# A change to a kernel

A Trainium2 kernel in Tile. Each change is traced through the code before it is run; then its result is given, and at the end why.

## The inputs

From the reference program:

~~~python
D_MODEL = 1024
BATCH = 1
SEQ = 512
DEPTH = 1
HEAD_DIM = 64
A_HEADS = 6
A_BRANCHES = ((128, 1), (512, 4), (2048, 16))
B_HEADS = 4
B_KEY_DIM = 32
B_VAL_DIM = 64
B_GATE_RANK = 16
B_GATE_TAU = 16.0
B_CHUNK = 16
C_HEADS = 6
C_BLOCK = 256
C_TOPK = 3
C_QCHUNK = 16
REL_BUCKETS = 32
REL_MAX_DIST = 2048
D_FF = 4 * D_MODEL
EPS = 1e-6
NEG_INF = -1e30
A_WIDTH = A_HEADS * HEAD_DIM
B_QK = B_HEADS * B_KEY_DIM
B_WIDTH = B_HEADS * B_VAL_DIM
C_WIDTH = C_HEADS * HEAD_DIM
MIX_WIDTH = A_WIDTH + B_WIDTH + C_WIDTH
IN_SIZES = (A_WIDTH, A_WIDTH, A_WIDTH, B_QK, B_QK, B_WIDTH, B_WIDTH, B_GATE_RANK, C_WIDTH, C_WIDTH, C_WIDTH)
IN_WIDTH = sum(IN_SIZES)
kernel_name = "hybrid_dilated_gla_moba_block"
_drawn_inputs = setup_inputs
def setup_inputs(seed: int = 0) -> dict:
    key = jax.random.key(seed)
    ks = jax.random.split(key, 14)
    f32 = jnp.float32
    nrm = lambda k, shape, s: (jax.random.normal(k, shape, f32) * s)
    return {
        "x": nrm(ks[0], (BATCH, SEQ, D_MODEL), 1.0),
        "norm1_w": 1.0 + nrm(ks[1], (DEPTH, D_MODEL), 0.02),
        "w_in": nrm(ks[2], (DEPTH, D_MODEL, IN_WIDTH), D_MODEL ** -0.5),
        "gla_w_a2": nrm(ks[3], (DEPTH, B_GATE_RANK, B_QK), B_GATE_RANK ** -0.5),
        "gla_b_a": nrm(ks[4], (DEPTH, B_QK), 0.1),
        "gla_norm_w": 1.0 + nrm(ks[5], (DEPTH, B_WIDTH), 0.02),
        "w_out": nrm(ks[6], (DEPTH, MIX_WIDTH, D_MODEL), MIX_WIDTH ** -0.5),
        "norm2_w": 1.0 + nrm(ks[7], (DEPTH, D_MODEL), 0.02),
        "w_ff1": nrm(ks[8], (DEPTH, D_MODEL, D_FF), D_MODEL ** -0.5),
        "w_ff2": nrm(ks[9], (DEPTH, D_FF, D_MODEL), D_FF ** -0.5),
        "rel_bias": nrm(ks[10], (REL_BUCKETS, A_HEADS + C_HEADS), 0.2),
        "final_norm_w": 1.0 + nrm(ks[11], (D_MODEL,), 0.02),
    }
def setup_inputs(seed=0):
    import zlib
    import numpy as np
    out = dict(_drawn_inputs(seed))
    spreads = {}
    factors = {'norm1_w': 3.58,
     'gla_b_a': 4.015,
     'gla_norm_w': 8.0,
     'norm2_w': 10.307,
     'final_norm_w': 8.026,
     'rel_bias': 3.944}
    for name, (base, spread) in spreads.items():
        noise = np.random.default_rng([zlib.crc32(name.encode()), seed]).standard_normal(out[name].shape)
        drawn = base * np.exp(spread * noise) if base else spread * noise
        out[name] = __import__('jax').numpy.asarray(drawn.astype(out[name].dtype))
    for name, factor in factors.items():
        out[name] = (out[name] * factor).astype(out[name].dtype)
    return out
~~~

## The kernel

This version passes the check below. Parts that the changes do not touch are left out, as marked.

~~~python
import math
from contextlib import ExitStack
import numpy as np
import concourse.bass as bass
import concourse.tile as tile
from concourse import mybir
from concourse._compat import with_exitstack
F32 = mybir.dt.float32
F32R = mybir.dt.float32r
I32 = mybir.dt.int32
AF = mybir.ActivationFunctionType
OP = mybir.AluOpType
AX = mybir.AxisListType
S = 512
D = 1024
KT = D // 128
NT = S // 128
NB = S // 128
EPS = 1e-6
BIG = 1e30
LEVELS = (64, 32, 16, 8, 4, 2, 1)
KBS = ((2,), (1, 3), (0,))
KO = (0, 1, 3, 4, 2, 5, 6, 7)
TAU = 1.0 / 16.0
LC, LT, LW, LN, WARM = 1.0, 0.5, 1.0, 0.0, 9
BIGS, SLOTS, WPAIRS, SCRATCH = 43, 22, 5, 2048
NC = 5
# ... lines 28 to 38 stand in the diff
    def __init__(self, eng, method, args, kw):
        self.eng, self.method, self.args, self.kw = eng, method, args, kw
        self.out = args[0]
        self.part = 128 if method == "dma_start" else args[0].shape[0]
        outs = [args[0]]
        inner = [a for a in list(args[1:]) + [v for k, v in kw.items() if k != "accum_out"] if isinstance(a, bass.AP)]
        if kw.get("accum_op") is not None:
            inner.append(args[0])
        if kw.get("accum_out") is not None:
            outs.append(kw["accum_out"])
        if method == "tensor_tensor_reduce":
            outs.append(inner.pop())
        self.outs = [part_name(o) for o in outs]
        self.ins = [part_name(a) for a in inner]
        n = 1
        for c in args[0].shape[1:]:
            n *= c
        if eng == "tensor":
            wide, long = inner[-1].dtype == F32, max(n, 250) / 2400
            if method != "matmul":
                self.cost = 0.109
            elif wide and inner[-1].shape[0] == 32:
                self.cost = 0.061
            elif wide:
                self.cost = n / 1200 if args[0].shape[0] == 64 else 0.002 + max(n / 600, 0.21)
            else:
                self.cost = 0.0135 + long
        elif eng == "scalar":
            few = sum(a.shape[-1] == 1 and n > 4 for a in inner) + ("accum_out" in kw)
            self.cost = 0.09 + n / 1200 + 0.093 * few
        elif eng == "vector":
# ... lines 70 to 73 left out
            rate = 2.1 if method == "tensor_tensor_scan" or method == "copy_predicated" and args[0].shape[-1] < 4 else rate
            self.cost = 0.075 + n * rate / 1000 + 0.06 * sum(a.shape[-1] == 1 and n > 4 for a in inner)
        elif eng == "gpsimd":
            self.cost = 0.15 + n * (0.9 if method == "memset" else 2.1) / 1000
        if method == "dma_start":
            self.cost = 0.06 if eng != "gpsimd" else 1.0 if "accum_op" in kw else 0.6
            self.size = 4 * n * args[0].shape[0] * (2 if "accum_op" in kw else 1)
# ... lines 81 to 89 left out
PE, ACT, DVE, POOL, SP = (Engine(n) for n in ("tensor", "scalar", "vector", "gpsimd", "sync"))
class Plan:
    LAT = 0.12
    def __init__(self, nc, resources):
        self.nc = nc
        self.part = dict(scalar=128, vector=128)
        self.clock = dict(tensor=0.0, scalar=0.0, vector=0.0, gpsimd=0.0, sync=0.0, dge=0.0, dma=0.0)
        self.ready = {}
        self.done = {}
        self.free = {k: [0.0] * n for k, n in resources.items()}
        self.streams = []
        self.now = 0.0
    def spawn(self, gen, prio=0):
        self.streams.append(dict(gen=gen, prio=prio, item=None, at=self.now, sent=None, n=len(self.streams)))
    def fire(self, key, t=None):
        self.done[key] = self.now if t is None else t
    def give(self, res):
        self.free[res].append(self.now)
    def start(self, op, at):
        shift = 0.12 * (op.eng in self.part and min(op.part, self.part[op.eng]) < 128)
        return max([self.clock[op.eng] + shift, at] + [self.ready.get(n, 0.0) for n in op.ins])
    def issue(self, op, at):
# ... lines 112 to 116 left out
        if op.method == "dma_start":
            self.clock["dge"] = max(self.clock["dge"], t) + 0.47
            self.clock["dma"] = max(self.clock["dma"], self.clock["dge"] + 0.65) + op.size / 360e3 * (1 + 0.3 * ("turn" in op.outs[0] + op.ins[0]))
            end = self.clock["dma"] + (ZL if op.outs[0][:2] == "zt" else 3.0 if op.outs[0][:2] == "wl" else 0.9 if op.eng != "gpsimd" or "accum_op" in op.kw else PL)
        for n in op.outs:
            self.ready[n] = max(self.ready.get(n, 0.0), end + self.LAT)
        return end
    def best(self, st):
        def end(o):
            return self.start(o, st["at"]) + o.cost + st["item"].late.get(o.eng, 0.0)
        return min(st["item"].ops, key=end) if isinstance(st["item"], Any) else st["item"]
    def run(self):
        while self.streams:
            cand, moved = None, False
            for st in list(self.streams):
                while True:
                    if st["item"] is None:
                        try:
                            moved = True
                            self.now = st["sent"] if st["sent"] is not None else st["at"]
# ... lines 137 to 141 left out
                    if isinstance(it, tuple):
# ... lines 143 to 145 left out
                        elif kind == "wait":
# ... lines 147 to 156 left out
                        continue
# ... lines 158 to 160 left out
                    if cand is None or (t, st["prio"], st["n"]) < cand[:3]:
                        cand = (t, st["prio"], st["n"], st, o)
                    break
            if cand is None:
                if moved:
                    continue
# ... lines 167 to 169 left out
            t, _, _, st, o = cand
# ... lines 171 to 175 left out
def hybrid_block_kernel(ctx: ExitStack, tc: tile.TileContext, x0_d, xT_d, x_d, w0_d, wv_d, wqk_d, w1_d, w2_d,
# ... lines 177 to 184 left out
    BANKS = dict(mm=2, s=2, pt=2, o=1, g=1)
    plan = Plan(nc, dict(BANKS, raw=3, w=WPAIRS, big=BIGS, raw1=9, raw2=8, part=5, lev=4, cnt=1, few=1))
    spawn, fire, give = plan.spawn, plan.fire, plan.give
    late = dict(copy=LC, tt=LT)
    def slot(name, dt=F32, shape=(128, 512)):
        return sp.tile(list(shape), dt, name=name, tag="slot", bufs=SLOTS)
    def big(name, dt=F32, shape=(128, 1024)):
        return wp.tile(list(shape), dt, name=name, tag="big", bufs=BIGS)
    def small(name, shape):
        return sp.tile(list(shape), F32, name=name, tag="small_" + "_".join(map(str, shape)), bufs=16 if shape[1] <= 2 else 8 if shape[1] == 4 else 3)
    def bank(tag, name):
        return ps.tile([128, 512], F32, name=name, tag=tag, bufs=BANKS[tag])
    def f32(ap):
        return ap.bitcast(F32)
    def copy(out, src):
        return Any(ACT.activation(out, src, AF.Copy), DVE.tensor_copy(out, src), late=dict(vector=late["copy"]))
    def tt(out, a, b, op, dve=None):
        return Any(DVE.tensor_tensor(out, a, b, op=op), POOL.tensor_tensor(out, a, b, op=op),
                   late=dict(vector=late["tt"] if dve is None else dve))
# ... lines 204 to 226 left out
    for _ in range(2):
# ... lines 228 to 234 left out
    for _ in range(8):
# ... lines 236 to 240 left out
    def piece(key, src, n=1024):
        pieces.append((key, src, n))
    def fetch():
        for key, src, n in pieces[1:]:
# ... lines 245 to 256 left out
            raw = raws[key] = big("wraw")
            yield SP.dma_start(raw[:, :n], src)
            fire(("raw", key))
    def parts(key, src, n=1024, dram=None):
# ... lines 261 to 263 left out
        hi = big("wh", F32R)
        lo = big("wl", F32R)
# ... lines 266 to 281 left out
        yield POOL.dma_start(lo, dram, accum_op=OP.add)
# ... lines 283 to 287 left out
    def cut():
        for key, src, n in pieces:
            if key[0] in ("x", "x3"):
                continue
            yield ("wait", ("raw", key))
# ... lines 293 to 342 left out
    def sums1(u):
# ... lines 344 to 352 left out
        if u < 2:
            yield ("wait", ("yr", 2, 1) if u == 0 else ("yr", 1, 1))
# ... lines 355 to 364 left out
        yield DVE.tensor_tensor(a21, a11, a21, op=OP.add)
        fire(("B1", u, 4))
        yield DVE.tensor_tensor(a11, s1, a11, op=OP.add)
        fire(("B1", u, 2))
        yield ("wait", ("cut1", u, 3))
        yield DVE.tensor_tensor(a12, a12, a11, op=OP.add)
# ... lines 371 to 375 left out
        for _ in range((0, 0, 1, 1, 1, 1, 1)[n] if u == 0 else (0, 0, 1, 0, 1, 2, 1)[n]):
            give("big")
        for _ in range((0, 0, 1, 1, 1, 1, 1)[n] if u == 0 else (0, 0, 0, 0, 1, 2, 1)[n]):
            give("raw1")
    quads = {}
    def fetch2():
        yield ("wait", ("cut1", 1, 3))
        for c in range(1, NC):
            last = c == NC - 1
            B[c] = {}
            for ns, q in (((0,), (0, 0)), ((4, 2) if last else (4, 2, 6), (1, 1)), ((1,), (1, 0)), ((6,), (1, 1)), ((3,), (0, 1)), ((5,), (1, 1))):
                if ns == (6,) and not last:
                    continue
                ts = []
# ... lines 390 to 402 left out
    def sums2(c, ns):
        def added(ts, q):
            for ip in range(2):
                yield POOL.dma_start(ts[ip], w2_d[c, q[0], q[1], ip], accum_op=OP.add)
        ts = B[c][ns[0]]
# ... lines 408 to 446 left out
        for ip in range(2):
# ... lines 448 to 451 left out
        for ip in range(2):
# ... lines 453 to 458 left out
        for ip in range(2):
# ... lines 460 to 463 left out
        for ip in range(2):
# ... lines 465 to 468 left out
    B = {}
# ... lines 470 to 497 left out
    def scaled_x(k):
        if k == 0:
# ... lines 500 to 505 left out
            yield ("wait", ("wh", ("0", 0)))
# ... lines 507 to 516 left out
        yield ACT.activation(xh[k], xT[k], AF.Copy, scale=nw[:, 0, k:k + 1])
# ... lines 518 to 525 left out
        yield DVE.tensor_tensor(ssx, ssx, sq, op=OP.add)
        fire(("ssx", k))
    def newton(y, m, t):
        yield DVE.tensor_tensor(t, y, y, op=OP.mult)
        yield DVE.scalar_tensor_tensor(t, t, -0.5, m, op0=OP.mult, op1=OP.mult)
        yield DVE.scalar_tensor_tensor(y, t, 1.5, y, op0=OP.add, op1=OP.mult)
    def rsqrt(y, m, t):
        yield ACT.activation(y, m, AF.Ln)
        yield ACT.activation(y, y, AF.Exp, scale=-0.5)
# ... lines 535 to 545 left out
        yield POOL.dma_start(gw, bass.AP(tensor=gw_d.tensor, offset=gw_d.offset, ap=[[0, 128], [1, 256]]))
# ... lines 547 to 568 left out
        yield DVE.tensor_tensor(dl, diag, f32(dh), op=OP.subtract)
# ... lines 570 to 573 left out
        yield [PE.matmul(rps, ones, d, start=(d is dh), stop=(d is dl)) for d in (dh, dl)]
# ... lines 575 to 605 left out
    hs = [{} for _ in range(NC)]
    def halves(c, f):
        j, ip, i = f // 4, f // 2 % 2, f % 2
        if (j, ip) not in hs[c]:
# ... lines 610 to 614 left out
    def mix_out(k, src, res, p=None):
# ... lines 616 to 633 left out
    def first():
        for k in range(KT):
            yield ("wait", ("xh", k) if k else "xh00")
            yield ("wait", ("wh", ("0", k)))
            wh, wl = loaded.pop(("0", k))
# ... lines 639 to 653 left out
    def gla():
# ... lines 655 to 672 left out
        yield PE.matmul(zps, wa2, alT, start=True, stop=True)
        ab = slot("ab")
        la = slot("la")
        yield ACT.activation(ab, zps, AF.Abs, bias=bav)
        yield DVE.tensor_scalar(la, zps, bav, 0.0, op0=OP.add, op1=OP.min)
# ... lines 678 to 680 left out
        yield DVE.tensor_tensor(kB, acc_k, R, op=OP.mult)
# ... lines 682 to 685 left out
        yield ACT.activation(ab, ab, AF.Exp, scale=-1.0)
        yield ACT.activation(ab, ab, AF.Ln, bias=1.0)
        yield DVE.tensor_tensor(la, la, ab, op=OP.subtract)
        b = slot("b")
        yield DVE.tensor_tensor_scan(b, smask, la, 0.0, op0=OP.mult, op1=OP.add)
        fire("b")
        attn = []
        for _ in range(2):
# ... lines 694 to 701 left out
        for l0 in range(0, len(LEVELS), 2):
# ... lines 703 to 718 left out
            if len(pair) == 1:
# ... lines 720 to 726 left out
                ops += [PE.matmul(up, kend[:, n * 128:(n + 1) * 128], vB[n // 2][:, n % 2, :], start=(n % 2 == 0), stop=True,
                                  skip_group_check=True) for n, up in enumerate(ups)]
# ... lines 729 to 770 left out
        for _ in range(3):
# ... lines 772 to 816 left out
        yield ACT.activation(ek, ek, AF.Exp, scale=TAU)
        yield DVE.tensor_tensor(ek, kB, ek, op=OP.mult)
# ... lines 819 to 821 left out
        yield ACT.activation(eq, b, AF.Exp, scale=TAU)
        yield DVE.tensor_tensor(eq, qB, eq, op=OP.mult)
        qk = slot("qk")
        yield DVE.tensor_tensor(qk, qB, kB, op=OP.mult)
# ... lines 826 to 840 left out
    def attention(e):
# ... lines 842 to 846 left out
        for p in range(6):
# ... lines 848 to 884 left out
            for kbs in KBS:
# ... lines 886 to 888 left out
                pt = bank("pt", "ptp")
# ... lines 890 to 899 left out
    def values():
        for ps_ in ((0, 1), (2, 3), (4, 5)):
# ... lines 902 to 914 left out
            for p, po in zip(ps_, pos):
# ... lines 916 to 923 left out
                for kbs in () if p in XP else KBS:
                    th = [st.pop(("th", p, e, kbs))[0] for e in range(2)]
                    n = 0
                    for kb in kbs:
                        w_ = slice(n, n + 512 - 128 * kb)
                        n = w_.stop
                        for e in range(2):
# ... lines 931 to 933 left out
                            ops.append(PE.matmul(po[rows, 128 * kb:], v, th[e][:, w_], start=(kb == 2), stop=(kb == 0),
                                                 skip_group_check=True))
# ... lines 936 to 945 left out
        yield ACT.activation(P, P, AF.Exp, bias=mn, scale=-1.0, accum_out=z[:, key[2]:key[2] + 1])
# ... lines 947 to 963 left out
    def moved(p, e, P):
# ... lines 965 to 973 left out
        both = ("turned", p) in plan.done
# ... lines 975 to 1001 left out
    def dense(acc, w, ah, al, first, last, ks=range(8), cols=slice(0, 512), k0=0):
        wh, wl = w
        ks = list(ks)
        for i, k in enumerate(ks):
            w_ = slice((k0 + i) * 128, (k0 + i + 1) * 128)
            yield [PE.matmul(acc, ww[:, w_], xx[:, cols], start=(first and i + j == 0),
                             stop=(last and i == len(ks) - 1 and j == 2))
                   for j, (ww, xx) in enumerate(((wh, ah[k]), (wh, al[k]), (wl, ah[k])))]
    def v_out(g, t, acc):
        n = 512 if g else 256
        v = vS[g, t] = vT[(g, t - t % 2) if g else (0, 0)][:, t % (2 if g else 4)]
        yield ACT.activation(v, acc[:, :n], AF.Copy, scale=rstd[:, t:t + 1])
        fire(("v", g, t))
        if not g:
            sg, rg = (x[:, t % 2] for x in gates[t // 2])
            yield ACT.activation(rg, acc[:, n:], AF.Copy, scale=nrstd[:, t:t + 1])
        give("mm")
# ... lines 1019 to 1021 left out
        yield [DVE.tensor_scalar(sg, rg, 80.0, None, op0=OP.min), DVE.tensor_tensor(rg, rg, gw, op=OP.mult)]
# ... lines 1023 to 1025 left out
    def v_proj(g):
        if not gates:
            gates.extend(tuple(slot(x, shape=(128, 2, 256)) for x in ("sg", "rg")) for _ in range(2))
        hl = []
        for c in range(4):
            yield ("wait", ("w", ("v", g, c)))
            hl.append(loaded.pop(("v", g, c)))
        for t in range(NT):
            yield ("take", "mm")
            acc = bank("mm", "vps")
            ts = slice(t * 128, (t + 1) * 128)
            for k in range(KT):
                wh, wl = hl[k // 2]
                w_ = slice((k % 2) * 512, (k % 2) * 512 + 512)
                yield [PE.matmul(acc, xx[:, ts], ww[:, w_], start=(k + j == 0), stop=(k == 7 and j == 2))
                       for j, (xx, ww) in enumerate(((xh[k], wh), (xl[k], wh), (xh[k], wl)))]
# ... lines 1042 to 1051 left out
            if t % (2 if g else 4) == 0:
                yield ("take", "big")
                vT[g, t] = big("v", shape=(128, 2, 512) if g else (128, 4, 256))
                if t:
                    fire("vT")
            spawn(v_out(g, t, acc), 0.5)
    def q_out(p, acc):
        yield ("wait", "R")
        tq = slot("tq")
        rv = bass.AP(tensor=acc.tensor, offset=acc.offset + 127, ap=[acc.ap[0], [128, NB], [-1, 128]])
        yield DVE.tensor_tensor(tq.rearrange("p (n l) -> p n l", l=128), rv,
                                Rn8.rearrange("p (n l) -> p n l", l=128), op=OP.mult)
        give("mm")
# ... lines 1065 to 1070 left out
        yield DVE.tensor_tensor(q2[0][64:128], tq[0:64], f32(q2[0][0:64]), op=OP.subtract)
        yield DVE.tensor_tensor(q2[1][0:64], tq[64:128], f32(q2[1][64:128]), op=OP.subtract)
        fire(("q", p))
    def k_out(p, acc):
        tk = slot("tk")
        yield DVE.tensor_tensor(tk, acc, R, op=OP.mult)
        give("mm")
# ... lines 1078 to 1087 left out
        yield DVE.tensor_tensor(kl[0][0:64], tk[0:64], f32(k2[0][0:64]), op=OP.subtract)
        yield DVE.tensor_tensor(kl[1][64:128], tk[64:128], f32(k2[1][64:128]), op=OP.subtract)
# ... lines 1090 to 1092 left out
    klz = [big("klz", F32R, (128, 2, 512)) for _ in range(3)]
    klz = [[k[:, e] for e in range(2)] for k in klz]
    for _ in range(3):
        plan.free["big"].pop()
    def qk_proj(p):
        for i, out in enumerate((q_out, k_out)):
            yield ("wait", ("w", ("qk", p, i)))
            yield ("take", "mm")
            acc = bank("mm", "qkps")
            yield from dense(acc, loaded.pop(("qk", p, i)), xh, xl, True, True)
            give_w()
            spawn(out(p, acc), 0.5)
    gates = []
    def gate(i):
# ... lines 1107 to 1109 left out
        y, d = (slot(x, shape=(128, 2, 256)) for x in ("y", "d"))
        yield ACT.activation(sg, sg, AF.Exp)
        yield ACT.activation(y, sg, AF.Ln, bias=1.0)
        yield ACT.activation(y, y, AF.Exp, scale=-1.0)
        yield [DVE.scalar_tensor_tensor(d, sg, 1.0, y, op0=OP.add, op1=OP.mult),
               DVE.scalar_tensor_tensor(d, d, -2.0, y, op0=OP.add, op1=OP.mult),
               DVE.tensor_tensor(rg, d, rg, op=OP.mult)]
        G.append(rg.rearrange("p t c -> p (t c)"))
# ... lines 1118 to 1120 left out
    yq = {}
    ssq = {}
    def square_sum(t, half):
        q = small("ssq", (128, 1))
        yield ACT.activation(slot("junk"), x3[t, half], AF.Square, accum_out=q)
        if t in ssq:
            yield DVE.scalar_tensor_tensor(ssq[t], q, 1.0 / D, ssq[t], op0=OP.mult, op1=OP.add)
            fire(("ssq", t))
        else:
            ssq[t] = small("m", (128, 1))
            yield DVE.tensor_scalar(ssq[t], q, 1.0 / D, EPS, op0=OP.mult, op1=OP.add)
    def inv_rms(t):
# ... lines 1133 to 1137 left out
        yield DVE.scalar_tensor_tensor(tmp, y, m, y, op0=OP.mult, op1=OP.mult)
        yield DVE.scalar_tensor_tensor(y, tmp, -3.0, y, op0=OP.add, op1=OP.mult)
        st["inv", t] = y
    def x2_out(t, half):
        both = t in ssq
        yield from square_sum(t, half)
        if both:
# ... lines 1145 to 1147 left out
            y0 = [slot("y0") for _ in range(2)]
            yield [DVE.scalar_tensor_tensor(y0[hf], x3[t, hf], y, st["nw2"][:, hf * 512:hf * 512 + 512], op0=OP.mult, op1=OP.mult)
                   for hf in range(2)]
            scaled.append(t)
            if len(scaled) == NT:
                give("big")
            for hf in range(2):
                spawn(y_out(t, hf, y0[hf]), 0)
    def load_nw():
        yield ("wait", ("values", 4))
        yield ("take", "big")
        st["nw2"] = t = big("nw2")
        yield SP.dma_start(t, bass.AP(tensor=nw2_d.tensor, offset=nw2_d.offset, ap=[[0, 128], [1, 1024]]))
        yield ACT.activation(t, t, AF.Copy, scale=-0.5)
        nc.scalar.preload_act_table_set("abs_reciprocal_sqrt_and_small")
        plan.clock["scalar"] += 1.3
        fire("nw2")
    scaled = []
    def y_out(t, half, y0):
        r = (("pt", "pt"), ("o", "g"))[t % 2][half]
        yield ("take", r)
        pt = bank(r, "yps")
# ... lines 1170 to 1206 stand in the diff
                yield ("wait", ("y", t, half))
            U[n] = yq[half, j][:2]
            fire(("U", n))
        yield ("wait", ("yq", 1, 0))
        for q in ((0, 0, 1), (3, 1, 1), (5, 1, 0)):
            spawn(whole(*q), 2)
        for t in range(2):
            yield ("wait", ("yr", t, 0))
        r11, r12, r21, r22 = (yq[q][-1] for q in ((0, 1), (0, 0), (1, 1), (1, 0)))
        yield ("take", "big")
        t1 = big("yt", shape=(128, 4, 256))
        yield DVE.tensor_tensor(t1, r12, r11, op=OP.subtract)
        give("big")
        yield from split(1, t1)
        for t in range(2):
            yield ("wait", ("yr", t, 1))
        yield DVE.tensor_tensor(t1, r22, t1, op=OP.subtract)
        yield from split(2, t1)
        yield DVE.tensor_tensor(r22, r12, r22, op=OP.subtract)
        give("big")
        yield from split(4, r22)
        give("big")
        yield DVE.tensor_tensor(r21, r21, t1, op=OP.subtract)
# ... lines 1230 to 1233 left out
    def square(h, key):
        yield Any(ACT.activation(h, h, AF.Square), DVE.tensor_tensor(h, h, h, op=OP.mult), late=dict(vector=1.0))
        fire(("hq", *key))
    def a_parts(c):
        def new(name, dt=F32):
            return slot(name, dt, (128, 2, 256))
        def split(n, src, sign=1):
            for ip in range(2):
                yield ("take", "part")
                hi, lo = new("Ah", F32R), new("Al", F32R)
                if sign > 0:
                    yield ACT.activation(hi, src[ip], AF.Copy)
                    yield DVE.tensor_tensor(lo, src[ip], f32(hi), op=OP.subtract)
                else:
                    yield ACT.activation(hi, src[ip], AF.Copy, scale=-1.0)
                    yield DVE.scalar_tensor_tensor(lo, src[ip], -1.0, f32(hi), op0=OP.mult, op1=OP.subtract)
                A[c, n, ip] = (hi, lo)
                fire(("A", c, n, ip))
        def quad(j, half):
            return [hs[c][j, ip][:, half] for ip in range(2)]
# ... lines 1254 to 1260 left out
        def ready(j, half):
            for ip in range(2):
                if c:
                    yield ("wait", ("hq", c, j, ip, half))
# ... lines 1265 to 1283 left out
        s3 = yield from made("s3", q00, q01, OP.subtract)
# ... lines 1285 to 1297 left out
        s1 = yield from made("s1", q01, q11, OP.subtract if c else OP.add)
        s2 = yield from made("s2", s1, q00, OP.subtract)
# ... lines 1300 to 1305 left out
        if not c:
            yield from split(1, q10)
            s4 = yield from made("s4", q10, s2, OP.subtract)
        else:
# ... lines 1310 to 1312 left out
            for ip in range(2):
                yield DVE.scalar_tensor_tensor(s4[ip], q10[ip], -1.0, s2[ip], op0=OP.mult, op1=OP.subtract)
# ... lines 1315 to 1321 left out
    def tag(c, b):
        return (dict(X="mm", Y="s", W="s") if not c else dict(X="s", Y="mm", W="pt") if c < NC - 1 else dict(X="s", Y="pt", W="mm"))[b]
    def add(c, i, q, accs, cols=(slice(0, 512),)):
        n, b_, _, targets = products(c)[i]
        for blk, half, sign in targets:
            t = 2 * blk + q
            if not c:
                yield ("wait", ("x3", t, half))
            if c == NC - 1 and n != 5:
                yield ("prio", 1.3 + i + 2 * (n == 4))
            if c and n == 0:
                yield ("take", tag(c, "Y"))
                bks[c]["Y", q] = [bank(tag(c, "Y"), "f2Y")]
                yield ACT.activation(bks[c]["Y", q][0], accs[0], AF.Copy)
                continue
            for acc, cs in zip(accs, cols):
                a, x = acc[:, :cs.stop - cs.start], x3[t, half][:, cs]
                yield DVE.tensor_tensor(x, a, x, op=OP.add) if sign > 0 else DVE.tensor_tensor(x, x, a, op=OP.subtract)
            if c in (0, NC - 1) and not any((blk, half) == g[:2] for p in products(c)[i + 1:] for g in p[3]):
                if not c:
                    spawn(x2_out(t, half), 0)
                else:
                    spawn(square_sum(t, half), 0)
                    spawn(weighted(t, half), 9)
        if not any(p[1] == b_ and not p[2] for p in products(c)[i + 1:]):
            give(tag(c, b_))
        fire(("add", c, b_, q))
    def tail(bk):
        ys = {}
        def total(t, acc, cs=slice(0, 512)):
            yield DVE.tensor_tensor(x3[t, 1][:, cs], x3[t, 1][:, cs], acc, op=OP.subtract)
        def squares(t, cs=slice(0, 512)):
            q = st["q", t] = small("ssq", (128, 1))
            yield ACT.activation(slot("junk")[:, cs], x3[t, 1][:, cs], AF.Square, accum_out=q)
        def mean(t):
            yield DVE.scalar_tensor_tensor(ssq[t], st.pop(("q", t)), 1.0 / D, ssq[t], op0=OP.mult, op1=OP.add)
# ... lines 1358 to 1360 left out
        def root(t):
            y, tmp = ys[t], small("tmp", (128, 1))
            yield DVE.scalar_tensor_tensor(tmp, y, ssq[t], y, op0=OP.mult, op1=OP.mult)
            yield DVE.scalar_tensor_tensor(y, tmp, -3.0, y, op0=OP.add, op1=OP.mult)
        def rows(t):
            return slice(t * 128, (t + 1) * 128)
        def second(t, cs=slice(0, 512), src=None):
            n, fs = cs.stop - cs.start, slice(512 + cs.start, 512 + cs.stop)
            of = slot("of")[:, :n]
            x_, f_ = (x3[t, 1][:, cs], fw[:, fs]) if src is None else (src, st["fwn"])
            yield DVE.scalar_tensor_tensor(of, x_, ys[t], f_, op0=OP.mult, op1=OP.mult)
            yield SP.dma_start(out_d[rows(t), fs], of)
        def first_half(t, eng, dma=SP):
            xw = st.pop(("xw", t))
            yield (ACT.activation(xw, xw, AF.Copy, scale=ys[t]) if eng is ACT else
                   eng.tensor_scalar(xw, xw, ys[t], None, op0=OP.mult))
            yield dma.dma_start(out_d[rows(t), :512], xw)
        c, one, two = NC - 1, slice(0, 256), slice(256, 512)
        yield ("wait", ("sum", c, 3, 0, 0))
        X = [bk["X", q][0] for q in range(2)]
        yield from total(2, X[0])
        fire(("add", c, "X", 0))
# ... lines 1383 to 1387 left out
        yield from total(3, X[1])
        yield from total(1, X[1][:, two], two)
        fire(("add", c, "X", 1))
        yield from squares(3)
        yield ("wait", "f2V")
        V = bk["X", 1][1][:, one]
        yield ACT.activation(V, x3[1, 1][:, two], AF.Copy, scale=-1.0)
# ... lines 1395 to 1401 left out
        yield from total(0, X[0])
# ... lines 1403 to 1408 left out
        yield from total(1, X[1][:, one], one)
# ... lines 1410 to 1417 left out
        yield ACT.activation(slot("junk")[:, one], V, AF.Square, scale=D ** -0.5, accum_out=q)
        yield DVE.tensor_tensor(ssq[1], q, ssq[1], op=OP.add)
        yield from estimate(1)
        yield from root(1)
        yield from second(1, two, V)
        yield ("wait", ("xw", 0))
        yield from first_half(0, ACT)
        yield ("wait", ("xw", 1))
        yield from first_half(1, ACT, ACT)
        yield from second(1, one)
    def weighted(t, half):
        yield ("wait", "fw")
        yield ("wait", ("w", ("2", NC - 1, 5, 1)))
        if "last w" not in st:
            st["last w"] = small("lw", (128, 1))
            yield POOL.tensor_copy(st["last w"], f32(loaded["2", NC - 1, 5, 1][1][:, :1]))
        st["xw", t] = xw = slot("xw")
        yield POOL.tensor_tensor(xw, x3[t, half], fw[:, half * 512:half * 512 + 512], op=OP.mult)
        fire(("xw", t))
    fw = None
    def load_fw():
        nonlocal fw
        yield ("wait", ("cut2", NC - 1, 1))
        yield ("take", "big")
        fw = big("fw")
        yield SP.dma_start(fw, bass.AP(tensor=fw_d.tensor, offset=fw_d.offset, ap=[[0, 128], [1, 1024]]))
        yield ACT.activation(fw, fw, AF.Copy, scale=-0.5)
# ... lines 1445 to 1453 stand in the diff
                if (j, ip) not in hs[c]:
                    yield ("take", "big")
                    hs[c][j, ip] = big("h", F32, (128, 2, 2, 256))
                h = hs[c][j, ip][:, half].rearrange("p a b -> p (a b)")
                if part is None:
                    yield ACT.activation(h, acc, AF.Relu)
                else:
                    yield DVE.tensor_tensor(h, acc, part, op=OP.add if ip or not half else OP.subtract)
                if r:
                    give(r)
                else:
                    fire(("uy", u, n))
                if part is not None:
# ... lines 1467 to 1478 stand in the diff
                yield ACT.activation(t, bk["Z" if n == 1 and not u else "VWV"[n]], AF.Copy)
                fire(("uy", u, n))
                if not u and n == 1:
                    give(tag1(u, "Z"))
                if not u and n == 2:
                    yield ("wait", ("uy", u, 1))
                    yield DVE.tensor_tensor(t, t, kept[1], op=OP.add)
                    yield from total(0, 0, bk["W"], t, tag1(u, "W"))
            elif n == 3:
                yield ("wait", ("uy", u, 0))
                yield from total(0, 1, bk["X"], kept.get(0), tag1(u, "X"))
            elif n == 4:
                yield from total(1, 0, bk["V"], kept[1], None)
            elif n == 5:
                yield from total(0, 0, bk["W"], kept[2], tag1(u, "W"))
            else:
                yield from total(1, 1, bk["V"], None, tag1(u, "V"))
        def units(u):
            bks, kepts = ({u: {}, u + 1: {}} for _ in range(2))
            for u, n in paired(u):
                bk, kept = bks[u], kepts[u]
                b_, new, after = (("V", True, None), ("W", True, None), ("V", False, 0), ("X", True, None),
                                  ("V", False, 2), ("W", False, 1), ("V", False, 4))[n]
                if not u and b_ == "W":
                    b_, new, after = ("W" if n == 5 else "Z"), True, None
                yield ("wait", ("w", ("1", u, n)))
                yield ("wait", ("U", n))
                if n == 3 and u > 1:
# ... lines 1507 to 1525 stand in the diff
            yield from units(u)
            if u == 6:
                for _ in range(6):
                    give("part")
            yield from ff2(u // 2 + 1)
    bks = {}
    def ff2(c):
            bk = bks[c] = {}
            if c == NC - 1:
                spawn(tail(bk), -3)
            for o, (n, b_, new, _) in enumerate(products(c)):
                if c and n == 1:
                    new = False
                for q in range(2):
                    if new:
                        yield ("take", tag(c, b_))
                        bk[b_, q] = [bank(tag(c, b_), "f2" + b_)]
                end = c == NC - 1 and n in (2, 3, 5)
                if end and n == 5:
                    yield ("take", "o")
                    bk[b_, 1].append(bank("o", "f2V"))
                    fire("f2V")
                halves = (slice(0, 256), slice(256, 512))
                one = (slice(0, 512),)
                cut_ = {q: halves if len(bk[b_, q]) == 2 else one for q in range(2)}
                steps = [(ip, i, q, (j,)) for q in range(2) for j in range(len(cut_[q])) for ip in range(2) for i in range(2)] if end or not c or n in (2, 3, 5) else [
                    (ip, i, q, range(len(cut_[q]))) for ip in range(2) for i in range(2) for q in range(2)]
                seen = {}
                for ip, i, q, js in steps:
# ... lines 1555 to 1557 left out
                    wh, wl = loaded["2", c, n, ip]
                    ts = slice(q * 128, q * 128 + 128)
                    m = seen[q, js[0]] = seen.get((q, js[0]), -1) + 1
                    if not new and m + js[0] == 0:
                        k_ = ("add", c, "X" if n == 1 else b_, q)
# ... lines 1563 to 1567 left out
                    for h_ in js:
                        cs = cut_[q][h_]
                        ws = slice(i * 512 + cs.start, i * 512 + cs.stop)
                        yield [PE.matmul(bk[b_, q][h_][:, :cs.stop - cs.start], aa[:, i, ts], ww[:, ws], start=(new and m + j == 0),
                                         stop=(m == 3 and j == 2), skip_group_check=True)
                               for j, (aa, ww) in enumerate(((ah, wh), (al, wh), (ah, wl)))]
# ... lines 1574 to 1582 left out
                    elif m == 3:
                        spawn(add(c, o, q, [bk[b_, q][h_] for h_ in js], [cut_[q][h_] for h_ in js]), -1 if end else 1 if c else 0)
# ... lines 1585 to 1605 left out
    for half in range(2):
        for t in range(NT):
            piece(("x3", t, half), x_d[t * 128:(t + 1) * 128, half * 512:half * 512 + 512])
    def first_x():
        for i, cs in enumerate((slice(0, 272), slice(272, 528))):
# ... lines 1611 to 1623 left out
    def start():
        key, src, n = pieces[0]
        yield ("take", "raw")
        yield ("take", "big")
        raw = raws[key] = big("wraw")
        yield ACT.dma_start(raw[:, :n], src)
        fire(("raw", key))
# ... lines 1631 to 1634 left out
        for t, _ in zr:
            yield POOL.memset(t, 0.0)
        yield ("take", "mm")
        warm = bank("mm", "warm")
        for _ in range(WARM):
            yield PE.matmul(warm[:, :128], f32(ones), f32(ones), start=True, stop=True)
        give("mm")
# ... lines 1642 to 1670 left out
def _constants():
# ... lines 1672 to 1691 left out
    for li, L in enumerate(LEVELS):
# ... lines 1693 to 1696 left out
def kernel(x, norm1_w, w_in, gla_w_a2, gla_b_a, gla_norm_w, w_out, norm2_w, w_ff1, w_ff2, rel_bias, final_norm_w):
# ... lines 1698 to 1704 left out
    aq, ak, av, bq, bk, bv, br, ba, cq, ck, cv = np.split(
# ... lines 1706 to 1727 left out
    for name, arr in ins.items():
        arr = np.ascontiguousarray(arr)
        arrays[f"in_{name}"] = arr
        args.append(nc.dram_tensor(f"in_{name}", arr.shape, mybir.dt.from_np(arr.dtype), kind="ExternalInput").ap())
    args.append(nc.dram_tensor("out_0", (512, 1024), F32, kind="ExternalOutput").ap())
# ... lines 1733 to 1736 left out
~~~

## The check

Each version is built for the chip and then run in the instruction-level simulator with its race detector on. The run must end, and the outputs must be finite and agree with the reference within bounds. A version can fail by a data race, a semaphore race, a deadlock, NaN or inf, wrong values, a read of memory that it has not written, or a refusal by the build. The simulator fills memory that was never written with NaN and refuses most reads of bytes that still belong to an earlier tile. Tile gives a tile its slot at its first write; tiles of one tag take their slots in the order in which the code first writes them, while other ready work may be reordered; a deadlock over slots is found when the kernel is built. The race detector takes semaphore waits and drains, with what follows from them, as order. Queue order serves between TensorE's matmuls and transposes, except in the row-tile case below; on another engine it does not order a compute instruction's write after an earlier compute instruction's read, whatever the distance. It also counts as data races, when nothing orders them, two engines on one PSUM bank and 32-partition quadrant, reads included; two matmuls from different row tiles of one tiling mode into one bank and quadrant; and two Pool instructions in which different Q7 cores both read or both write the same 16 partitions, the cores being counted from each operand's start partition. A wait on an engine's compute instruction covers its earlier compute instructions. Most reads of SBUF or PSUM bytes last written under another tensor's name are refused, padding included.

## Change 1, to the kernel above

~~~diff
--- before.py
+++ after.py
@@ -28,11 +28,14 @@
 ZL, PL = 4.5, 3.2
 XP = (0, 1, 2, 3, 4)
 NH = 4
+MERGED = {3: range(2, 8), 6: range(2, 6)}
 def part_name(ap):
     name = ap.tensor.name
     if name[:2] in ("xh", "xl"):
         return f"{name}:{ap.offset // 512 % 2}"
-    if name[:2] in ("yh", "yl", "yr"):
+    if name[:2] in ("yh", "Uh"):
+        return f"{name}:{ap.offset // 128 % 4}"
+    if name[:2] in ("yr", "ya", "yl"):
         return f"{name}:{ap.offset // 128 % 2}"
     return name
 class Op:
@@ -1170,37 +1173,46 @@
         yield [PE.transpose(pt[:, i * 128:(i + 1) * 128], y0[:, i * 128:(i + 1) * 128], ident) for i in range(4)]
         src = pt.rearrange("p (k c) -> p k c", k=4)
         yield ("wait", ("yq", half, t // 2))
-        *split_, raw = (x[:, :, t % 2 * 128:t % 2 * 128 + 128] for x in yq[half, t // 2])
+        *split_, raw = yq[half, t // 2]
+        ts = slice(t % 2 * 128, t % 2 * 128 + 128)
         if split_:
-            hi, lo = split_
-            if half == t // 2:
-                yield ACT.activation(hi, src, AF.Copy)
-                yield DVE.tensor_tensor(lo, src, f32(hi), op=OP.subtract)
-            else:
-                yield ACT.activation(hi, src, AF.Copy, scale=-1.0)
-                yield DVE.scalar_tensor_tensor(lo, src, -1.0, f32(hi), op0=OP.mult, op1=OP.subtract)
+            wide = len(split_[0].shape) == 4 and split_[0].shape[1] == 2
+            for src_, hi, lo in ([(src[:, 2 * s_:2 * s_ + 2], y[:, :, 0, ts], y[:, :, 1, ts]) for s_, y in enumerate(split_)] if wide else
+                                 [(src, split_[0][:, :, ts], split_[1][:, :, ts])]):
+                if half == t // 2:
+                    yield ACT.activation(hi, src_, AF.Copy)
+                    yield DVE.tensor_tensor(lo, src_, f32(hi), op=OP.subtract)
+                else:
+                    yield ACT.activation(hi, src_, AF.Copy, scale=-1.0)
+                    yield DVE.scalar_tensor_tensor(lo, src_, -1.0, f32(hi), op0=OP.mult, op1=OP.subtract)
             fire(("y", t, half))
-        yield ACT.activation(raw, src, AF.Copy)
+        yield ACT.activation(raw[:, :, ts], src, AF.Copy)
         give(r)
         fire(("yr", t, half))
     def y_tiles():
         yield ("wait", ("values", 4))
         for j in (1, 0):
             for kh in range(2):
-                kinds = (("yh", F32R), ("yl", F32R), ("yr", F32))[2 * (kh == j == 0):]
+                kinds = (("yh", "yh") if {(0, 1): 0, (1, 1): 3, (1, 0): 5}.get((kh, j)) in MERGED else ("ya", "yl")) * (kh + j > 0) + ("yr",)
                 for _ in kinds:
                     yield ("take", "big")
-                yq[kh, j] = [big(n, d, (128, 4, 256)) for n, d in kinds]
+                yq[kh, j] = [big(n, F32R, (128, 2, 2, 256)) if n == "yh" else big(n, F32 if n == "yr" else F32R, (128, 4, 256)) for n in kinds]
                 fire(("yq", kh, j))
     U = {}
     def y_sums():
         def split(n, src):
             yield ("take", "big")
             yield ("take", "big")
-            hi, lo = big("Uh", F32R, (128, 4, 256)), big("Ul", F32R, (128, 4, 256))
-            yield ACT.activation(hi, src, AF.Copy)
-            yield DVE.tensor_tensor(lo, src, f32(hi), op=OP.subtract)
-            U[n] = (hi, lo)
+            if n not in MERGED:
+                U[n] = hi, lo = big("Ua", F32R, (128, 4, 256)), big("Ul", F32R, (128, 4, 256))
+                yield ACT.activation(hi, src, AF.Copy)
+                yield DVE.tensor_tensor(lo, src, f32(hi), op=OP.subtract)
+                fire(("U", n))
+                return
+            U[n] = [big("Uh", F32R, (128, 2, 2, 256)) for _ in range(2)]
+            for s_, t in enumerate(U[n]):
+                yield ACT.activation(t[:, :, 0], src[:, 2 * s_:2 * s_ + 2], AF.Copy)
+                yield DVE.tensor_tensor(t[:, :, 1], src[:, 2 * s_:2 * s_ + 2], f32(t[:, :, 0]), op=OP.subtract)
             fire(("U", n))
         def whole(n, half, j):
             for t in (2 * j, 2 * j + 1):
@@ -1445,9 +1457,81 @@
         st["fwn"] = slot("fwn")[:, :256]
         yield ACT.activation(st["fwn"], fw[:, 768:], AF.Copy, scale=-1.0)
         fire("fw")
+    def merged(u):
+        return [n for n, us in MERGED.items() if u in us]
     def ffn():
         def tag1(u, b_):
-            return dict(V="mm", W="o", X="g")[b_] if u > 1 else dict(V=("s", "mm"), W="og", X=("s", "mm"), Z="s")[b_][u]
+            wide = dict(V=6, W=5, X=3).get(b_) in merged(u)
+            return dict(V=(("mm", "mm"), ("o", "g"))[u % 2] if wide else ("mm",), W=("pt", "pt")[:1 + wide], X=("s", "s")[:1 + wide])[b_] if u > 1 else dict(V=("s", "mm"), W="og", X=("s", "mm"), Z="s")[b_][u]
+        def wide_out(u, n, bk, kept):
+            c, j = u // 2 + 1, u % 2
+            def block(ip, half):
+                if (j, ip) not in hs[c]:
+                    yield ("take", "big")
+                    hs[c][j, ip] = big("h", F32, (128, 2, 2, 256))
+                return hs[c][j, ip][:, half]
+            def regions(h, accs, m):
+                if len(accs) == 1:
+                    return [(h.rearrange("p a b -> p (a b)"), accs[0])] * (not m)
+                return [(h[:, i], a[:, m * 256:m * 256 + 256]) for i, a in enumerate(accs)]
+            def moved_in(h, accs):
+                for o, a in regions(h, accs, 0):
+                    yield ACT.activation(o, a, AF.Copy)
+                yield from added(h, accs, (1,))
+            def added(h, accs, parts_=(0, 1), src=None):
+                ms = [m for m in parts_ if not m or any(x in seen for x in merged(u))]
+                for m in ms:
+                    for (o, a), (s_, _) in zip(regions(h, accs, m), regions(h if m or src is None else src, accs, m)):
+                        yield DVE.tensor_tensor(o, a, s_, op=OP.add)
+            def freed(b_):
+                for r in tag1(u, b_):
+                    give(r)
+            def finish(h, ip, half):
+                f = h.rearrange("p a b -> p (a b)")
+                yield ACT.activation(f, f, AF.Relu, scale=1.0 if ip or half else -1.0)
+                yield from square(f, (c, j, ip, half))
+            if n == 0:
+                rs = tag1(u, "X")
+                bk["X"] = []
+                for i, r in enumerate(rs):
+                    yield ("take", r)
+                    bk["X"].append(bank(r, "f1X"))
+                xs, vs = bk["X"], bk["V"]
+                both = 0 in merged(u)
+                if len(xs) == len(vs):
+                    pairs_ = [(x, v) if both or len(xs) == 1 else (x[:, :256], v[:, :256]) for x, v in zip(xs, vs)]
+                elif len(xs) == 1:
+                    pairs_ = [(xs[0][:, i * 256:i * 256 + 256], vs[i][:, :256]) for i in range(2)]
+                else:
+                    pairs_ = [(xs[i][:, :256], vs[0][:, i * 256:i * 256 + 256]) for i in range(2)]
+                for x, v in pairs_:
+                    yield ACT.activation(x, v, AF.Copy, scale=-1.0)
+                if len(xs) == 2 and not both:
+                    for x, (_, v) in zip(xs, pairs_):
+                        yield ACT.activation(x[:, 256:], v, AF.Copy, scale=0.0)
+                fire(("uy", u, n))
+                return
+            ip, half = {1: (1, 0), 2: (0, 0), 3: (0, 1), 4: (1, 0), 5: (0, 0), 6: (1, 1)}[n]
+            b_ = "?WVXVWV"[n]
+            seen = [x for x in dict(V=(0, 2, 4, 6), W=(1, 5), X=(0, 3))[b_] if x <= n]
+            h = slot("up", shape=(128, 2, 256)) if n < 3 else (yield from block(ip, half))
+            if n < 3:
+                kept[n] = h
+            if n in (4, 5):
+                yield ("wait", ("uy", u, n - 3))
+                yield from added(h, bk[b_], src=kept[n - 3])
+            elif n in (3, 6) and not any(x in seen for x in merged(u)) and len(bk[b_]) == 1:
+                yield ACT.activation(h.rearrange("p a b -> p (a b)"), bk[b_][0], AF.Relu)
+                freed(b_)
+                yield from square(h.rearrange("p a b -> p (a b)"), (c, j, ip, half))
+                return
+            else:
+                yield from moved_in(h, bk[b_])
+            fire(("uy", u, n))
+            if n in (3, 5, 6):
+                freed(b_)
+            if n > 2:
+                yield from finish(h, ip, half)
         def unit_out(u, n, bk, kept):
             c, j = u // 2 + 1, u % 2
             def total(ip, half, acc, part, r):
@@ -1467,12 +1551,6 @@
                     yield ACT.activation(h, h, AF.Relu, scale=1.0 if ip or half else -1.0)
                 yield from square(h, (c, j, ip, half))
             if n == 5 and not u:
-                return
-            if n == 0 and u > 1:
-                yield ("take", tag1(u, "X"))
-                bk["X"] = bank(tag1(u, "X"), "f1X")
-                yield ACT.activation(bk["X"], bk["V"], AF.Copy, scale=-1.0)
-                fire(("uy", u, n))
                 return
             if n < 3:
                 t = kept[n] = slot("up")
@@ -1507,19 +1585,30 @@
                     new, after = False, 0
                 if new:
                     r = tag1(u, b_)
-                    yield ("take", r)
-                    bk[b_] = bank(r, "f1" + b_)
+                    for x in (r,) if u < 2 else r:
+                        yield ("take", x)
+                    bk[b_] = bank(r, "f1" + b_) if u < 2 else [bank(x, "f1" + b_) for x in r]
                 if after is not None:
                     yield ("wait", ("uy", u, after))
                 wh, wl = loaded["1", u, n]
-                uh, ul = U[n]
                 for i in range(2):
                     for k in range(4):
                         w_ = slice(k * 256 + i * 128, k * 256 + i * 128 + 128)
-                        yield [PE.matmul(bk[b_][:, i * 256:i * 256 + 256], ww[:, w_], xx[:, k], start=(new and i + k + m == 0),
+                        uh, ul = (U[n][k // 2][:, k % 2, m] if n in MERGED else U[n][m][:, k] for m in range(2))
+                        if n in merged(u):
+                            both = U[n][k // 2][:, k % 2].rearrange("p a b -> p (a b)")
+                            yield [PE.matmul(bk[b_][i], wh[:, w_], both, start=(new and k == 0), stop=(k == 3), skip_group_check=True),
+                                   PE.matmul(bk[b_][i][:, :256], wl[:, w_], uh, start=False, stop=(k == 3), skip_group_check=True)]
+                            continue
+                        single = u < 2 or len(bk[b_]) == 1
+                        acc = (bk[b_] if u < 2 else bk[b_][0])[:, i * 256:i * 256 + 256] if single else bk[b_][i][:, :256]
+                        yield [PE.matmul(acc, ww[:, w_], xx, start=(new and i * single + k + m == 0),
                                          stop=(k == 3 and m == 2), skip_group_check=True)
                                for m, (ww, xx) in enumerate(((wh, uh), (wh, ul), (wl, uh)))]
                 give_w()
+                if u > 1:
+                    spawn(wide_out(u, n, bk, kept), 1)
+                    continue
                 spawn(unit_out(u, n, bk, kept), 1)
         for u in range(0, 8, 2):
             spawn(a_parts(u // 2 + 1), 2)
~~~

### Trace

1. The hunks, in order:
- `MERGED = {3: range(2, 8), 6: range(2, 6)}` is new, and `part_name` gets new name keys.
- `y_out`, `y_tiles` and `y_sums.split` give products 3 and 6 two tiles of (128, 2, 2, 256) that hold hi and lo side by side. Other tiles are renamed "ya" and "Ua". Tag stays "big".
- `tag1` returns tuples for u > 1, with V in mm,mm / o,g / mm, W in pt, and X in s,s.
- `wide_out` is new and serves u > 1. `unit_out` loses its `n == 0 and u > 1` block.
- `units` takes one or two banks and issues two matmuls per (i, k) for merged products.

2. Does `part_name` carry any synchronisation? Its results feed `self.ready`, `op.ins` and `op.outs` in the planner's clock estimate. Real waits come from the tile dependencies. The name keys therefore carry no synchronisation; they change the planner's estimates and what it picks from them, the emission order and the engine of an `Any`.

3. The y tiles. For (kh, j) = (1, 1) the dictionary gives 3, which is in MERGED, so kinds are "yh", "yh", "yr". For (0, 1) and (1, 0) they are "ya", "yl", "yr". For (0, 0), `* (kh + j > 0)` leaves ("yr",). The counts of `take big` are 3, 3, 3 and 1, as the old slice gave. `*split_, raw` gives two, two, two and zero split tiles.

4. Who writes the wide y bytes? With s_ = 0, `src[:, 0:2]` is (128, 2, 128) and `y[:, :, 0, ts]` is (128, 2, 128); lo goes to index 1 of the same tile. s_ = 1 covers k = 2, 3. Both values of `t % 2` fill 256 columns. `whole` waits for the ("y", t, half) fires before ("U", 3). `U[3] = yq[1, 1][:2]` is exactly the pair of wide tiles. Every byte is written under its own name before a matmul can be emitted.

5. `split(6, ...)`: two "Uh" tiles against two takes, index 0 hi by ACT, index 1 lo by DVE as `src - f32(hi)`. The call for 6 stands in left-out lines; nothing printed contradicts it. The fire follows both tiles.

6. Indices in `units`, u = 0, n = 3: `U[n][k // 2][:, k % 2, m]` is a 256-column operand for k = 0..3, m = 0, 1, so uh and ul keep their meaning. For u = 2, n = 3, `both` is (128, 512), hi then lo, contiguous. wh·both writes columns 0:512 of bank i and wl·uh adds at 0:256. The sum of the two column halves is wh·hi + wl·hi + wh·lo, the same three terms as before. One bank holds 512 fp32, so the output fits.

7. Written bits in V, u = 2. `bk["V"]` has two banks, `single` is False, and `start=(new and i * single + k + m == 0)` is true for each i at k = m = 0. So n = 0 clears each bank, and columns 0:256 get bits. Products 2 and 4 add there. Product 6 is merged with new False: columns 256:512 have clear bits, so k = 0 overwrites and k = 1..3 add. The Trainium skill's PSUM page says a matmul without first_mm overwrites where the bit is clear. Columns 256:512 come out right and without a stale read: for n = 2 and 4 `seen` contains no merged product, so `added` skips m = 1 and only `a[:, :256]` is read.

8. Written bits in X. ACT seeds x[:, :256] with -v and x[:, 256:] with v times 0.0, then product 3 adds with start False. By the same page, ACT writes leave bits alone, so the bits of both s banks must already be set over all 512 columns. The previous tenant is `ff2(1)`'s X in "s", q = 0 and 1, whose matmuls cover `slice(0, 512)` with M = 128 after one start. Bits are set everywhere. u = 3 inherits banks that u = 2's product 3 wrote without start, so the bits survive. ff2(2) and ff2(3) again cover the full width. This closes.

9. The reverse dependence: `add` seeds Y by ACT in "mm" for c = 1..3 and adds without start. After u = 2 and u = 4, mm's upper columns were set by merged product 6, so all 512 bits are set. For c = 4, Y is in "pt", where W stayed one bank covering both halves. Would a missing product 6 matter? For u = 6, 7, V is single, product 0 writes both 256 halves of mm, and W of c = 4 starts anew.

10. u = 6, 7. V has one bank, X two: `pairs_` maps `vs[0][:, i*256:...]` to `xs[i][:, :256]`, then zeroes x[:, 256:]. n = 6 meets `len(bk[b_]) == 1` with nothing merged in `seen`, giving Relu straight from PSUM and one give of "mm". n = 3 remains wide. Shapes agree.

11. Signs in `wide_out`. Old `total` added for n = 4 (ip 1) and n = 5 (neither), and applied scale -1 only at ip = half = 0; `finish` does the same. Product 3 has its seed -V inside X. `tensor_tensor(o, a, s_)` has one PSUM input and in-place SBUF output, which VectorE allows.

12. Can banks deadlock? u = 2 holds mm×2, pt, s×2; u = 3 holds o, g, pt and waits for s×2. Could each hold one s? The ff2(1) `add` streams that give s were spawned before `units(2)`, and `run` scans `list(self.streams)` in spawn order, so u = 2's stream meets freed s banks first. u = 2's product 3 later gives both in one `freed` loop. The old single "g" already made the second unit wait on the first. `paired` and the take lines are left out, so this rests on the order of the printed scan. o and g return at product 6 of u = 3 and 5, before ff2(4) takes "o".

13. Could `block` create one h tile twice? n = 6 follows ("uy", u, 4), so (j, 1) is safe. n = 3 and n = 5 share (j, 0), with the check and the take split by a yield, in the same form as in `total`; it bites only if "big" is empty then, and the totals of takes are unchanged.

14. Slots: n = 0 takes no slot for u > 1, n = 1 and 2 take "up" as before; (128, 2, 256) is 2 KiB per partition, equal to (128, 512).

15. Weighing: no step found a wrong index, an unwritten read or an illegal operand. Residual risk lies in the two-at-a-time take of "s" and in left-out lines. The riskiest new access is product 3's accumulation on the ACT-seeded 512 columns of X; the full-width `ff2` X matmuls that leave those bits set close it. The forecast is a pass.

Verdict before the run: it passes the check (chance of passing: 82 in 100).

### Result

The version passed the check.

## Why change 1 passed

A near version read memory that it had not written, or went out of bounds:

~~~text
RuntimeError: Attempt to read data for psum tensor f1X_3727 (id: 148) accessed memory that's potentially conflicting with
  - f2X_3369 (line 199, id: 139)
~~~

From that version to this one:

~~~diff
--- before.py
+++ after.py
@@ -1507,4 +1507,7 @@
                 for x, v in pairs_:
                     yield ACT.activation(x, v, AF.Copy, scale=-1.0)
+                if len(xs) == 2 and not both:
+                    for x, (_, v) in zip(xs, pairs_):
+                        yield ACT.activation(x[:, 256:], v, AF.Copy, scale=0.0)
                 fire(("uy", u, n))
                 return
~~~

The weak spot is X for u = 2 to 7. Product 3 is merged there, so `tag1` gives X two "s" banks, and each `PE.matmul(bk[b_][i], wh[:, w_], both, start=(new and k == 0), ...)` writes 512 columns with `new` False. Product 0 is not in `MERGED`, so `both` in `wide_out` is False and `ACT.activation(x, v, AF.Copy, scale=-1.0)` seeds only columns 0:256.

The near version stopped at that. Columns 256:512 still held bytes written as f2X, the earlier "s" tensor. The PSUM page says a matmul without first_mm adds where the bit is set, and f2X's matmuls had likely set those bits. The refused read of f1X is likely product 3's accumulation; the message names the tensors, not the instruction.

The passing version adds `ACT.activation(x[:, 256:], v, AF.Copy, scale=0.0)` before `fire(("uy", u, n))`, which product 3 awaits. The upper half is then written under f1X's own name, and zero is the seed the page calls safe whether the bit is set or clear.

V needs no such line: product 0 starts both its banks, so product 6 finds clear bits above column 256 and overwrites. The check's rule on bytes last written under another name decides the case.

On a chip. No chip run of this version is shown, and a pass in the simulator leaves that open.

The trace in hindsight. The forecast was right, but it closed the riskiest access with the wrong line. Step 8 decided it: it found the place and quoted the zero seed.

Step 8 is false in "must already be set over all 512 columns". Only columns 0:256, seeded with -v, need set bits; columns 256:512 hold 0 and are right either way.

Step 15 is false in "the full-width `ff2` X matmuls that leave those bits set close it". The near version had the same ff2 matmuls and was refused; for the upper half the zero write closes it.

Step 11 is false in "in-place SBUF output" for products 4 and 5, where `src=kept[n - 3]` makes `added` read the kept slot and write the h block; the verdict does not turn on it.

Step 5 (the call for 6), step 8 (`products`) and step 12 (`paired`, part of `run`) rested on left-out lines. The pass settles step 12's doubt over the two "s" takes and step 13's over a doubled h tile, for this build.

To carry over. When a change widens an accumulating matmul without start over an engine-seeded PSUM bank, check that every added column is written under the new tensor's name first, with zero where no seed is meant; set written bits alone make it add an earlier tile's data.
